# A change to a kernel

A Trainium2 kernel in raw Bass. Each change is traced through the code before it is run; then its result is given, and at the end why.

## The inputs

From the reference program:

~~~python
D_MODEL = 2048
BATCH = 1
SEQ = 256
DEPTH = 1
N_HEADS_MLA = 8
Q_LORA_RANK = 512
KV_LORA_RANK = 512
QK_NOPE_DIM = 128
QK_ROPE_DIM = 64
QK_HEAD_DIM = QK_NOPE_DIM + QK_ROPE_DIM
V_HEAD_DIM = 128
MLA_WIDTH = N_HEADS_MLA * V_HEAD_DIM
N_HEADS_SB = 8
SB_HEAD_DIM = 128
SB_WIDTH = N_HEADS_SB * SB_HEAD_DIM
D_FF = -(-8 * D_MODEL // (3 * 256)) * 256
D_IN = Q_LORA_RANK + KV_LORA_RANK + QK_ROPE_DIM + 3 * SB_WIDTH + 2 * D_MODEL
Q_BLOCK = 128
ROPE_THETA = 10000.0
EPS = 1e-6
D_MIX = D_MODEL
SSD_WIDTH = D_MIX // 2
ATT_WIDTH = D_MIX - SSD_WIDTH
SSD_HEAD_DIM = 64
SSD_HEADS = SSD_WIDTH // SSD_HEAD_DIM
SSD_GROUPS = 2
SSD_STATE = 128
SSD_CHUNK = 128
CONV_WIDTH = 4
CONV_CH = SSD_WIDTH + 2 * SSD_GROUPS * SSD_STATE
ATT_HEAD_DIM = 64
ATT_HEADS = ATT_WIDTH // ATT_HEAD_DIM
ATT_KV_HEADS = 4
ATT_GROUP = ATT_HEADS // ATT_KV_HEADS
KV_WIDTH = ATT_KV_HEADS * ATT_HEAD_DIM
CMP_BLOCK = 32
CMP_STRIDE = 16
CMP_HIDDEN = 256
SEL_BLOCK = 64
N_SELECT = 16
WINDOW = 512
def setup_inputs(seed=0):
    out = dict(first_inputs(seed))
    for name, value in second_inputs(seed + 1).items():
        if name != "x":
            out[name + "_2"] = value
    return out
def setup_inputs(seed=0):
    import zlib
    import numpy as np
    out = dict(_drawn_inputs(seed))
    spreads = {}
    factors = {'g_norm1': 5.475,
     'g_norm2': 3.36,
     'g_q_latent': 8.0,
     'g_kv_latent': 8.0,
     'g_q_head': 8.0,
     'g_k_head': 8.0,
     'conv_b_2': 48.924,
     'cmp_pe_k_2': 64.0,
     'cmp_pe_v_2': 22.94,
     'attn_norm_w_2': 8.0,
     'd_skip_2': 64.0,
     'ssd_norm_w_2': 27.791,
     'cmp_w1_k_2': 8.0,
     'cmp_w2_k_2': 8.0,
     'cmp_w1_v_2': 3.764,
     'cmp_w2_v_2': 2.865,
     'ffn_norm_w_2': 8.0}
    for name, (base, spread) in spreads.items():
        noise = np.random.default_rng([zlib.crc32(name.encode()), seed]).standard_normal(out[name].shape)
        drawn = base * np.exp(spread * noise) if base else spread * noise
        out[name] = jnp.asarray(drawn.astype(out[name].dtype))
    for name, factor in factors.items():
        out[name] = (out[name] * factor).astype(out[name].dtype)
    return out
~~~

## The kernel

This version passes the check below. Parts that the changes do not touch are left out, as marked.

~~~python
import numpy as np
import concourse.bass as bass
from concourse import mybir
F32 = mybir.dt.float32
F32R = mybir.dt.float32r
BF16 = mybir.dt.bfloat16
I32 = mybir.dt.int32
ALU = mybir.AluOpType
ACT = mybir.ActivationFunctionType
AX_X = mybir.AxisListType.X
P = 128
SEQ = 256
T = SEQ // P
D = 2048
KD = D // P
CW = 512
RAW, HI, LO = 4, 4, 2
ADA, ADA_K = 4, 2
# ... lines 19 to 23 left out
        self.sp = self.pe = self.act = self.dve = lambda eng, u, s: None
# ... lines 25 to 31 left out
class Gemm:
    def __init__(self, at, weights, k, n, lhs, cols=None, peeled=PEELED, k0=0):
        self.turn = None
        self.needs = None
        self.first_done = None
        self.beside = Beside()
        self.weights, self.n, self.lhs, self.k0 = weights, n, lhs, k0
        self.peeled = peeled
        self.S = k // 2
        self.col = cols or (lambda u: (CW * u, 2 * CW))
        self.w, self.c = at["w"], at["c"]
        at["w"] += n * self.S
        at["c"] += n
        self.hook_at = min(4, 3 * self.S // 4)
        assert self.S % 2 == 0 or n <= 2 * peeled
    def slots(self, u, j):
        for s in range(self.S):
            yield s, Count(self.w + u * self.S + s, 2 * self.S, j)
class Count:
    def __init__(self, first, per=0, j=None):
        self.first, self.per, self.j = first, per, j
    def __add__(self, n):
        return Count(self.first + n, self.per, self.j)
    def __sub__(self, n):
        return self + -n
    def __mod__(self, n):
        assert self.j is None or self.per % n == 0
        return self.first % n
    def times(self, n, of=1):
        assert self.j is None or self.per % of == 0
        return Count(self.first // of * n, self.per // of * n, self.j)
    @property
    def above_zero(self):
        assert self.j is None or self.first + self.per * PEELED > 0
        return self.j is not None or self.first > 0
    @property
    def value(self):
        return self.first if self.j is None else self.first + self.per * self.j
# ... lines 70 to 109 left out
def program(nc, A, out):
# ... lines 111 to 113 left out
    def place(name, at, shape, dt=F32):
# ... lines 115 to 121 left out
    XT = 57344
# ... lines 123 to 130 left out
    SM = 94208
    cols = place("cols", SM, [P])
# ... lines 133 to 161 left out
    ps = [nc.alloc_psum_tensor(f"ps{i}", [P, CW], F32) for i in range(8)]
# ... lines 163 to 175 left out
    raw_used, hi_ready, w_used = sem("raw_used"), sem("hi_ready"), sem("w_used")
    evac_done = sem("evac_done")
    ada_even, ada_block, ada_summed, ada_taken = (sem(f"ada_{n}") for n in ("even", "block", "summed", "taken"))
    turn_filled, turn_scaled = sem("turn_filled"), sem("turn_scaled")
    turn_hi, turn_lo = sem("turn_hi"), sem("turn_lo")
    start = sem("start_loaded")
    def wview(name):
        return A[name].rearrange("o (c p) n -> p (o c) n", p=P)
    at = dict(w=0, c=0)
    lhs_x = lambda part, k, t: (xt_lo if part else xt_hi)[:, k, t * P:(t + 1) * P]
    lhs_y = lambda part, k, t: (yt_lo if part else yt_hi)[:, k, t * P:(t + 1) * P]
    g_in = [Gemm(at, wview("w_in"), n, 16, lhs_x, peeled=8, k0=k0) for k0, n in ((0, 4), (4, 6), (10, 6))]
# ... lines 188 to 235 left out
    class Ada:
# ... lines 237 to 248 left out
        def load(self, sp, n=1):
            for v in range(self.loads, self.loads + n):
# ... lines 251 to 254 left out
                sp.dma_start(self.tile(v), wview("w_ada")[:, ADA_K * s:ADA_K * (s + 1), col:col + width]
                             ).then_inc(ada_first[v] if v < 2 * self.per else ada_loaded[v % ADA], 16)
            self.loads += n
        def multiply(self, dve, n=1):
            for v in range(self.slots, self.slots + n):
                b, s = divmod(v, self.per)
                width = self.blocks[b][1]
                rows = self.tile(v)
                if v < 2 * self.per:
                    dve.wait_ge(ada_first[v], 16)
                else:
                    dve.wait_ge(ada_loaded[v % ADA], 16 * ((v - 2 * self.per) // ADA) + 16)
                for k, part in enumerate((acc[:, b % 2, 0:width], acc_odd[:, 0:width])):
                    weight = ccol[:, ADA_K * s + k:ADA_K * s + k + 1]
                    if v >= 1:
                        dve.wait_ge((ada_even, ada_used)[k], v)
                    if s == 0:
                        if k == 0 and b > 1:
                            dve.wait_ge(ada_summed, b - 1)
                        if k == 1 and b > 0:
                            dve.wait_ge(ada_block, b)
                        ins = dve.tensor_scalar(part, rows[:, k, :], weight, None, ALU.mult)
                    else:
                        ins = dve.scalar_tensor_tensor(part, rows[:, k, :], weight, part, ALU.mult, ALU.add)
                    ins.then_inc((ada_even, ada_used)[k], 1)
                if s == self.per - 1:
                    dve.wait_ge(ada_used, v + 1)
                    part = acc[:, b % 2, 0:width]
                    dve.tensor_tensor(part, part, acc_odd[:, 0:width], ALU.add).then_inc(ada_block, 1)
            self.slots += n
# ... lines 285 to 306 left out
    ada = Ada()
    def sync_gemm(sp, g):
        def chunk(u, j, before):
            for s, w in g.slots(u, j):
                if j is None:
                    g.beside.sp(sp, u, s)
                if (w + (1 - RAW)).above_zero:
                    sp.wait_ge(raw_used, (w + (1 - RAW)).value)
                first, step = g.col(u)
                k = g.k0 + 2 * s
                src = halves(g, u)[:, k:k + 2, bass.ds(Count(first, step, j).value, CW)]
                sp.dma_start(raw[:, w % RAW, :, :], src).then_inc(loaded[w % RAW], 16)
        in_pairs(sp, g, chunk)
    def weights_high(act, w):
        act.wait_ge(loaded[w % RAW], (w.times(16, RAW) + 16).value)
        if (w + (1 - HI)).above_zero:
            act.wait_ge(w_used, (w + (1 - HI)).value)
        act.activation(w_hi[:, w % HI, :, :], raw[:, w % RAW, :, :], ACT.Copy).then_inc(hi_ready, 1)
    def weights_low(dve, w):
        dve.wait_ge(hi_ready, (w + 1).value)
        if (w + (1 - LO)).above_zero:
            dve.wait_ge(w_used, (w + (1 - LO)).value)
        dve.tensor_tensor(w_lo[:, w % LO, :, :], raw[:, w % RAW, :, :], w_hi[:, w % HI, :, :].bitcast(F32),
                          ALU.subtract).then_inc(raw_used, 1)
    def scalar_gemm(act, g, evac, carried=None, ahead=0):
        def hook(u, j):
            if evac:
                act.wait_ge(w_used, Count(g.w + (u + 1) * g.S, 2 * g.S, j).value)
                evac(Count(g.c + u, 2, j), u, j)
        def chunk(u, j, before):
            for s, w in g.slots(u, j):
                if s == g.hook_at and before and g.S != 2:
                    hook(u - 1, j)
                if g.turn and not before:
                    g.turn.high(act, s)
                if before or s >= ahead:
                    weights_high(act, w)
                if j is None:
                    if carried and not before and s == min(3, g.S - 1):
                        carried()
                    g.beside.act(act, u, s)
            if g.S == 2 and before:
                hook(u - 1, j)
        in_pairs(act, g, chunk)
        return lambda: hook(g.n - 1, None)
    def vector_gemm(dve, g, evac=None, carried=None, ahead=0):
        def hook(u, j):
            if evac:
                dve.wait_ge(w_used, Count(g.w + (u + 1) * g.S, 2 * g.S, j).value)
                evac(Count(g.c + u, 2, j), u, j)
        def chunk(u, j, before):
            for s, w in g.slots(u, j):
                if s == g.hook_at and before and g.S != 2:
                    hook(u - 1, j)
                if g.turn and not before:
                    if s == 0:
                        g.turn.scaled(dve, 0)
                    if s + 1 < g.S:
                        g.turn.scaled(dve, s + 1)
                    g.turn.low(dve, s)
                if before or s >= ahead:
                    weights_low(dve, w)
                if j is None:
                    if carried and not before and s == min(2, g.S - 1):
                        carried()
                    g.beside.dve(dve, u, s)
            if g.S == 2 and before:
                hook(u - 1, j)
        in_pairs(dve, g, chunk)
        return lambda: hook(g.n - 1, None)
    def tensor_gemm(pe, g, middle=None):
        def by_tokens(c, u, w):
            for t in range(T):
# ... lines 380 to 382 left out
                for s in (g.S - 2, g.S - 1):
# ... lines 384 to 395 left out
                    if t == 1:
                        mm.then_inc(w_used, 1)
# ... lines 398 to 400 left out
        def chunk(u, j, before):
# ... lines 402 to 405 left out
            for s, w in g.slots(u, j):
# ... lines 407 to 428 left out
                mm.then_inc(w_used, 1)
# ... lines 430 to 433 left out
    def keep_busy(pe, n, bank):
        for _ in range(n):
            pe.matmul(bank[:, :], ident16[:, :], ident16[:, None, :].broadcast_to([P, 4, P]), start=True, stop=True)
    turns = dict(n=0, split=0, low=0)
    class Turn:
# ... lines 439 to 445 left out
        def fill(self, pe, v):
            n = self.at + v
            if max(n - 2, self.at) > 0:
                pe.wait_ge(turn_scaled, max(n - 2, self.at))
            if self.after:
                self.after(pe, v)
            for k in range(2):
                for t in range(T):
                    mm = pe.transpose(ps_turn[n % 3][:, k * SEQ + t * P:k * SEQ + (t + 1) * P],
                                      self.src(2 * v + k, t), ident)
            mm.then_inc(turn_filled, 1)
        def ready(self, pe, v):
            if self.bias:
                pe.wait_ge(turn_lo, self.at_low + v + 1)
            else:
                pe.wait_ge(turn_scaled, self.at + v + 1)
        def scaled(self, dve, v):
# ... lines 463 to 472 left out
            last.then_inc(turn_scaled, 1)
        def low(self, dve, v):
# ... lines 475 to 483 left out
            elif self.scale is None:
                dve.tensor_tensor(self.lo[:, pair, :].rearrange("p a b -> p (a b)"), bank[:, :],
                                  self.hi[:, pair, :].rearrange("p a b -> p (a b)").bitcast(F32),
                                  ALU.subtract).then_inc(turn_scaled, 1)
            else:
# ... lines 489 to 492 left out
                last.then_inc(turn_scaled, 1)
        def high(self, act, v):
            n, pair = self.at + v, slice(2 * v, 2 * v + 2)
            bank = ps_turn[n % 3]
            if self.bias:
                act.wait_ge(turn_scaled, n + 1)
# ... lines 499 to 521 left out
    class Plain:
# ... lines 523 to 525 left out
        def tensor(self, pe):
            for v, (ins, _) in enumerate(self.units):
                n = self.at + v
                pe.wait_ge(turn_scaled, n - 2)
# ... lines 530 to 533 left out
        def vector(self, dve):
            for v, (_, copy) in enumerate(self.units):
                n = self.at + v
                dve.wait_ge(turn_filled, n + 1)
                copy(ps_turn[n % 3]).then_inc(turn_scaled, 1)
# ... lines 539 to 541 left out
    class Units:
# ... lines 543 to 545 left out
        def fill(self, pe, v):
            n = self.at + v
            pe.wait_ge(turn_scaled, n - 2)
            self.units[v][0](pe, ps_turn[n % 3]).then_inc(turn_filled, 1)
        def take(self, dve, v):
            n = self.at + v
            dve.wait_ge(turn_filled, n + 1)
            self.units[v][1](dve, ps_turn[n % 3]).then_inc(turn_scaled, 1)
# ... lines 554 to 612 left out
    BL = 3 * P
    H = 8
# ... lines 615 to 617 left out
    zs = place("zs", XT + 16384, [H, BL])
# ... lines 619 to 624 left out
    lat = [(place(f"lat{L}_hi", hi, [4, SEQ], F32R), place(f"lat{L}_lo", lo, [4, SEQ], F32R))
# ... lines 626 to 629 left out
    turn_lat = [latent_turn(0)]
# ... lines 631 to 637 left out
    turn_sb = Plain([sb_unit(d, c, u, s) for u in range(H // 2)
                     for d, c, s in ((qsb, Q0, sb_scale), (ksb, K0, 1.0))])
    z_filled, z_copied, z_abs, z_exp, z_log = (sem(f"z_{n}") for n in ("filled", "copied", "abs", "exp", "log"))
    z_even = sem("z_even")
    m_ready, neg_ready, arg_ready = sem("m_ready"), sem("neg_ready"), sem("arg_ready")
    tail_filled, a_ready = sem("tail_filled"), sem("a_ready")
    yb_filled, yb_hi, yb_lo = sem("yb_filled"), sem("yb_hi"), sem("yb_lo")
    gates_ready = sem("gates_ready")
    def keys_by_queries(pe, bank, lhs, rhs, start=True, stop=True):
        pe.matmul(bank[:, 0:SEQ], lhs(0), rhs(0, SEQ), start=start, stop=stop)
        return pe.matmul(bank[:, SEQ:BL], lhs(1), rhs(P, SEQ), start=start, stop=stop)
    def sb_tensor(pe):
        turn_sb.tensor(pe)
# ... lines 651 to 682 stand in the diff
                                 ALU.subtract).then_inc(neg_ready, 1)
# ... lines 684 to 712 stand in the diff
                act.wait_ge(z_copied, h + 1)
                act.activation(soft(h), zs[:, h, :], ACT.Abs).then_inc(z_even, 1)
                act.wait_ge(z_even, h // 2 + 1)
            else:
                act.wait_ge(z_abs, h // 2 + 1)
            act.activation(soft(h), soft(h), ACT.Exp, scale=-1.0).then_inc(z_exp, 1)
# ... lines 719 to 731 stand in the diff
        c0, c1 = ((GB0, NIN), (GA0, GB0))[i // 2]
        act.activation(proj[:, i % 2, c0:c1], proj[:, i % 2, c0:c1], ACT.Sigmoid).then_inc(gates_ready, 1)
    lat_sq = [place(f"lat_sq{i}", at_i, [CW]) for i, at_i in enumerate((197120, 199168, SCR + 4096, SCR + 6144))]
    rms_lat = Rms([proj[:, t, L * CW:(L + 1) * CW] for L in range(2) for t in range(T)], CW,
# ... lines 736 to 747 stand in the diff
    rope_k = proj[:, :, 512:1024].rearrange("p t (h d) -> p t h d", d=ROPE)
    rope_q_tmp = place("rope_q_tmp", SCR, [2, T, 8, 32])
    rope_k1 = place("rope_k1", SCR + 5120, [T, ROPE])
# ... lines 751 to 773 left out
    def small_vector(dve):
        dve.wait_ge(start_turned, 1)
        dve.tensor_copy(cols[:, :], ps_turn[0][:, 0:P]).then_inc(start_cols, 1)
# ... lines 777 to 796 left out
    def shift_columns(dve, vec, ks, gain):
        r = ROWS[gain][0]
        dve.wait_ge(ada_taken, ada.takes)
        dve.scalar_tensor_tensor(scol[:, 0, ks], acol[:, (vec + 1) * KD + ks.start:(vec + 1) * KD + ks.stop], 1.0,
                                 cols[:, r + ks.start:r + ks.stop], ALU.add, ALU.mult).then_inc(shifted, 1)
# ... lines 802 to 805 left out
    def gate_tensor(pe, i):
        pe.wait_ge(ada_taken, ada.sums)
# ... lines 808 to 830 left out
    def first_units(dve):
        for v in range(2):
# ... lines 833 to 835 left out
            last.then_inc(turn_scaled, 1)
        ada.take(dve, 1)
        shift_columns(dve, 0, slice(0, 4), "g1")
        dve.wait_ge(turn_scaled, 2)
# ... lines 840 to 854 left out
    def turn_x_scalar(act):
        act.wait_ge(shifted, 1)
        act.wait_ge(turn_scaled, 2)
# ... lines 858 to 875 left out
        g.beside.pe, g.beside.act, g.beside.dve = pe, act, dve
    g_in[0].needs = lambda pe, s: turn_x.ready(pe, s)
    g_in[1].needs = lambda pe, s: turn_x.ready(pe, 2 + s)
    g_in[2].needs = lambda pe, s: turn_x.ready(pe, 5 + s)
# ... lines 880 to 944 left out
    def evac_gate_b(c, u, j):
        col = Count(GB0 + CW * u, 2 * CW, j).value
        if u == 0 and j is None:
            nc.vector.wait_ge(gates_ready, 4)
            nc.vector.wait_ge(evac_done, g_ukv.c + g_ukv.n)
# ... lines 950 to 959 left out
    evac_uq = evac_scalar_to(lambda t, c: proj[:, t, bass.ds(Q0 + c, CW)])
# ... lines 961 to 963 left out
            act.activation(etmp[:, t * 64:(t + 1) * 64], proj[:, t, 1024:1088], ACT.Square,
                           accum_out=pesum[:, t:t + 1]).then_inc(sq_ready, 1)
    def head_square(act, i):
# ... lines 967 to 973 stand in the diff
        act.activation(sq_junk[:, i % 2, 0:w], src, ACT.Square,
                       accum_out=hstat[:, i // 16, 8 * t + h:8 * t + h + 1]).then_inc(sq_ready, 1)
    def heads_sums(dve):
        dve.wait_ge(sq_ready, T + 32)
        for t in range(T):
            dve.tensor_scalar(hs(1)[:, t, :], hs(1)[:, t, :], pesum[:, t:t + 1], None, ALU.add).then_inc(hn, 1)
# ... lines 980 to 996 left out
    def rope_key(dve):
# ... lines 998 to 1011 left out
        dve.tensor_tensor(x2, x2, t2, ALU.add).then_inc(roped_k, 1)
    def rope_queries(dve, step):
        wide = lambda a: a[:, :, None, :].broadcast_to([P, T, 8, 32])
# ... lines 1015 to 1021 stand in the diff
            dve.wait_ge(roped_q, 1)
            dve.tensor_tensor(t1, x2, wide(sin1), ALU.mult).then_inc(roped_q, 1)
            dve.tensor_tensor(t2, x1, wide(sin1), ALU.mult).then_inc(roped_q, 1)
        if step == 2:
# ... lines 1026 to 1028 left out
        if step == 3:
            dve.wait_ge(roped_q, 5)
            dve.tensor_tensor(x1, x1, t1, ALU.subtract).then_inc(roped_q, 1)
            dve.tensor_tensor(x2, x2, t2, ALU.add).then_inc(roped_q, 1)
    def qk_unit(dst, src, u, take):
        def fill(pe, bank):
            for k in range(2):
                for t in range(T):
                    mm = pe.transpose(bank[:, k * SEQ + t * P:k * SEQ + (t + 1) * P], src(t, 2 * u + k), ident)
            return mm
# ... lines 1039 to 1057 left out
    def mla_tensor(pe):
        pe.wait_ge(turn_scaled, turn_qk.at + 12)
        pe.wait_ge(ada_taken, ada.sums)
        pe.wait_ge(gate_rows, 1)
        pe.wait_ge(evac_done, g_psb.c + 3)
        for i in range(H + 4):
            if i < H:
                h = i
                if h == 2:
                    pe.wait_ge(evac_done, g_psb.c + 4)
# ... lines 1068 to 1133 left out
    def mla_scalar(act):
# ... lines 1135 to 1138 left out
        for i in range(H + 3):
# ... lines 1140 to 1148 left out
            if i >= 3:
                h = i - 3
                act.wait_ge(pt_filled, h + 1)
                act.activation(ptb[:, h % 2, :], pt_bank[h % 2][:, 0:BL], ACT.Copy).then_inc(pt_ready, 1)
# ... lines 1153 to 1158 left out
    g_pmla = Gemm(at, wview("w_proj_mla"), 8, 4, lhs_y, peeled=2)
    g_pmla.needs = lambda pe, s: pe.wait_ge(ya_lo, s + 1)
    merge_step = sem("merge_step")
    def evac_merge(c, u, j):
# ... lines 1163 to 1165 left out
        nc.vector.wait_ge(merge_step, Count(2 * u + 2, 4, j).value)
# ... lines 1167 to 1171 left out
    turn_m = Turn(lambda k, t: proj[:, t, GA0 + k * P:GA0 + (k + 1) * P], KD, xt_hi, xt_lo,
                  after=lambda pe, v: pe.wait_ge(evac_done, g_pmla.c + v // 2 + 1))
    g_out = Gemm(at, wview("w_out"), KD, 4, lhs_x, peeled=2)
    turned_beside(g_pmla, turn_m, {(2, 0): 0, (2, 1): 1, (3, 0): 2, (3, 1): 3})
    turned_beside(g_out, turn_m, {(0, 0): 4, (0, 1): 5, (0, 3): 6, (0, 4): 7})
    g_out.needs = turn_m.ready
# ... lines 1178 to 1180 left out
    def evac_residual(g, gate):
        first = res_n["n"]
        res_n["n"] += g.n * T if gate is not None else 0
        def evac(c, u, j):
            col = Count(CW * u, 2 * CW, j).value
            if gate is not None:
# ... lines 1187 to 1189 left out
                nc.vector.wait_ge(res_step, Count(first + 2 * u + 2, 4, j).value)
# ... lines 1191 to 1201 left out
    g_out.first_done, out_first = sem("out_first_tokens"), sem("out_first_added")
    def evac_out_last(dve):
        for t in range(T):
            if t == 0:
                dve.wait_ge(g_out.first_done, 1)
            else:
                dve.wait_ge(w_used, g_out.w + 4 * g_out.S)
# ... lines 1209 to 1212 left out
            dve.tensor_tensor(x[:, t, col], x[:, t, col], restmp[:, t, :], ALU.add).then_inc((out_first, evac_done)[t], 1)
# ... lines 1214 to 1224 left out
    def squares1(act, q):
        if q < 3:
            act.wait_ge(evac_done, g_out.c + q + 1)
        for t in range(T):
            if q == 3:
                act.wait_ge((out_first, evac_done)[t], (1, g_out.c + 4)[t])
# ... lines 1231 to 1241 left out
    def norm1_vector(dve):
        dve.wait_ge(sq1, 8)
        dve.tensor_reduce(total1, sums1, AX_X, ALU.add).then_inc(norm1, 1)
# ... lines 1245 to 1249 left out
    class Ffn:
        def __init__(self, name, w_gate, w_up, up0, w_down, scale, bias, gate, source=None, peeled=2):
            at_pair = lambda u: ((u % 2) * up0 + CW * (u // 2), CW)
            self.source = source
            after = lambda pe, v: pe.wait_ge(evac_done, (source or g_out).c + v // 2 + 1)
# ... lines 1255 to 1287 left out
            def down_needs(pe, s):
                pe.wait_ge(turn_scaled, self.at + min(s + 1, KF // 2))
# ... lines 1290 to 1312 left out
        def low(self, dve, pair):
            for v in range(2):
                n, m, k = self.unit(pair, v)
                dve.wait_ge(turn_hi, (m + 1).value)
                dve.tensor_tensor(ht_lo[:, bass.ds(k, 2), :].rearrange("p a b -> p (a b)"), ps_turn[v][:, :],
                                  ht_hi[:, bass.ds(k, 2), :].rearrange("p a b -> p (a b)").bitcast(F32),
                                  ALU.subtract).then_inc(turn_scaled, 1)
        def fill(self, pe, pair, c_end):
            pe.wait_ge(evac_done, c_end.value)
            for v in range(2):
                n, m, _ = self.unit(pair, v)
                pe.wait_ge(turn_scaled, (n - v).value)
                for k in range(2):
                    for t in range(T):
                        mm = pe.transpose(ps_turn[v][:, k * SEQ + t * P:k * SEQ + (t + 1) * P],
                                          hbuf[:, t, (2 * v + k) * P:(2 * v + k + 1) * P], ident)
                mm.then_inc(turn_filled, 1)
# ... lines 1330 to 1367 left out
        def tensor(self, pe):
            if not self.source:
                pe.wait_ge(evac_done, g_out.c + 3)
# ... lines 1371 to 1374 left out
            def middle(u, j):
                if u % 2 == 0 and (j is not None or u > 0):
                    self.fill(pe, Count(u // 2 - 1, 1, j), Count(self.g.c + u, 2, j))
# ... lines 1378 to 1381 left out
    w_f1 = wview("w_ffn_in")
    ffn1 = Ffn("ffn1", w_f1, w_f1, 5632, wview("w_ffn_out"),
               lambda k: scol[:, 0, k:k + 1], lambda k: acol[:, 3 * KD + k:3 * KD + k + 1], gt2, peeled=5)
    stations = [(g_in[0], u, s, (2 - s if u < 6 else 1 if u < 13 else 0)) for u in range(16) for s in range(2)]
# ... lines 1386 to 1393 stand in the diff
    stations += [(g_out, u, s, 1 if s < (7, 6, 6, 5)[u] else 0) for u in range(4) for s in range(8)]
    stations += [(ffn1.g, u, s, 1 if 1 <= u < 9 and s % 2 == 0 else 0) for u in range(10) for s in range(8)]
    ada_slots, ada_sums, ada_takes = {}, {}, {}
    total, done = 2 * ada.per, 2
    for i, (g, u, s, n) in enumerate(stations):
        total += n
        ada_slots[g, u, s] = n
        while total >= ada.per * (done + 1):
            later = [k[:3] for k in stations[i + 1:] if k[0] or k[2] == 0]
# ... lines 1403 to 1408 left out
    def ada_beside(g):
        sp0, pe0, dve0 = g.beside.sp, g.beside.pe, g.beside.dve
        def sp(eng, u, s):
# ... lines 1412 to 1425 left out
        g.beside.sp, g.beside.pe, g.beside.dve = sp, pe, dve
    def next_group(g, first_unit, ks, last):
# ... lines 1428 to 1441 left out
            if step(u, s) == 1:
                turn_x.scaled(eng, first_unit + 2)
        g.beside.pe, g.beside.act, g.beside.dve = pe, act, dve
# ... lines 1445 to 1474 stand in the diff
        if 2 <= 2 * u + s <= 5:
            rope_queries(eng, 2 * u + s - 2)
    g_ukv.beside.act, g_ukv.beside.dve = ukv_act, ukv_dve
# ... lines 1478 to 1502 left out
    def psb_dve(eng, u, s):
# ... lines 1504 to 1515 left out
        for v in FILLS.get(n - 1, ()):
            if v == 4:
                eng.wait_ge(turn_scaled, turn_qk.at + 4)
            if v >= 4:
                turn_qk.take(eng, v)
    g_psb.beside.pe, g_psb.beside.act, g_psb.beside.dve = psb_pe, psb_act, psb_dve
# ... lines 1522 to 1525 left out
        if (u, s) == (9, 5):
            gate_vector(eng, 1)
    def gate2_act(eng, u, s):
# ... lines 1529 to 1535 stand in the diff
        if (u, s) == (0, 0):
            turn_x_scalar(act)
        if (u, s) == (2, 0):
# ... lines 1539 to 1543 left out
    g_in[0].beside.act, g_in[0].beside.dve = front_act, front_dve
    out_pe, out_act = g_out.beside.pe, g_out.beside.act
# ... lines 1546 to 1553 left out
    g_out.beside.pe, g_out.beside.act = out_tensor, out_scalar
# ... lines 1555 to 1575 left out
    turn_a = Turn(lambda k, t: x[:, t, k * P:(k + 1) * P], KD, xt_hi, xt_lo, lambda k: rowcols("ga", k),
                  after=lambda pe, v: pe.wait_ge(evac_done, ffn1.down.c + v // 2 + 1))
# ... lines 1578 to 1590 left out
    ffn1.down.beside.pe, ffn1.down.beside.act, ffn1.down.beside.dve = down1_turns_pe, down1_turns_act, down1_turns_dve
# ... lines 1592 to 1594 left out
    g_b1.needs = turn_a.ready
# ... lines 1596 to 1604 left out
    g_b1.beside.act, g_b1.beside.dve = norm_a_act, norm_a_dve
# ... lines 1606 to 1609 left out
    def norm_a_scalar(act):
        act.wait_ge(evac_done, ffn1.down.c + 4)
# ... lines 1612 to 1648 left out
    def xbc_unit(u):
        def fill(pe, bank):
            for k in range(2):
                for t in range(T):
                    mm = pe.transpose(bank[:, k * SEQ + t * P:k * SEQ + (t + 1) * P],
                                      proj2[:, t, XBC + (2 * u + k) * P:XBC + (2 * u + k + 1) * P], ident)
            return mm
# ... lines 1656 to 1658 left out
    def xs_unit(t, m):
        def fill(pe, bank):
            for k in range(4):
                mm = pe.transpose(bank[:, k * P:(k + 1) * P], xc[:, 4 * m + k, t * P:(t + 1) * P], ident)
            return mm
        return fill, lambda dve, bank: dve.tensor_copy(xs[:, t, 512 * m:512 * (m + 1)], bank[:, :])
    def g_unit(g):
        def fill(pe, bank):
            return keys_by_queries(pe, bank, lambda kt: xc[:, 8 + g, kt * P:(kt + 1) * P],
                                   lambda a, z: xc[:, 10 + g, a:z])
        return fill, lambda dve, bank: dve.tensor_copy(gT[:, g, :], bank[:, 0:BL])
    def sums_fill(pe, bank):
        cum, after = const[:, C_CUM:C_CUM + P], const[:, C_AFTER:C_AFTER + P]
# ... lines 1672 to 1695 left out
    def seg_tensor(pe):
        for h in range(HS):
            yield seg_at(h)
            if h < 2:
                pe.wait_ge(turn_scaled, units.at + 13)
# ... lines 1701 to 1713 left out
            pe.matmul(b[:, 2 * P:BL], ident16[:, :], maskt, start=False, stop=True).then_inc(seg_filled, 1)
    def y_tensor(pe):
        for h in range(HS):
            yield seg_at(h) + 3
            if h == 0:
                pe.wait_ge(turn_scaled, units.at + 13)
# ... lines 1720 to 1735 left out
    def conv_vector(dve):
        for q in range(3):
            for n in range(16):
# ... lines 1739 to 1742 left out
                if j == 0:
                    dve.wait_ge(turn_scaled, units.at + c // 2 + 1)
                    dve.wait_ge(ssd_v, ssd_v_at["pad"])
                    dve.tensor_scalar(xc[:, c, :], src, w, None, ALU.mult).then_inc(conv, 1)
                else:
                    dve.wait_ge(conv, 16 * q + n - 3)
                    dve.scalar_tensor_tensor(xc[:, c, :], src, w, xc[:, c, :], ALU.mult, ALU.add).then_inc(conv, 1)
    def ssd_vector(dve):
# ... lines 1751 to 1753 left out
        dve.tensor_tensor(dtv[:, :, :], proj2[:, :, DT:DT + 16], bc(brd[:, 128:144]), ALU.add).then_inc(ssd_v, 1)
# ... lines 1755 to 1758 left out
        dve.scalar_tensor_tensor(dtv[:, :, :], dtv[:, :, :], 0.0, dtl[:, :, :], ALU.max, ALU.add).then_inc(ssd_v, 1)
# ... lines 1760 to 1766 left out
        for t in range(T):
            yield 46 + t
            dve.wait_ge(turn_scaled, units.at + 10)
# ... lines 1770 to 1775 left out
        for f in range(2):
# ... lines 1777 to 1779 left out
            for t in range(T):
                o = ys[:, t, 512 * f:512 * (f + 1)]
                dve.tensor_tensor(o, o, ps_y[t][:, :], ALU.add).then_inc(ssd_v, 1)
# ... lines 1783 to 1803 left out
    def decay_scalar(act):
# ... lines 1805 to 1809 left out
        for h in range(HS):
            yield seg_at(h) + 1
            act.wait_ge(seg_filled, h + 1)
            if h < 1:
                act.wait_ge(turn_scaled, units.at + 13)
# ... lines 1815 to 1831 left out
    def q_fill(src, u):
        def fill(pe, bank):
            for k in range(2):
                for t in range(T):
                    mm = pe.transpose(bank[:, k * SEQ + t * P:k * SEQ + (t + 1) * P],
                                      src[:, t, (2 * u + k) * P:(2 * u + k + 1) * P], ident)
            return mm
# ... lines 1839 to 1842 left out
    def flat_unit(n):
        i, pair = divmod(n, 2)
        c0 = (KC0, VC0)[i] + P * pair
        def fill(pe, bank):
            for k in range(2):
                for t in range(T):
                    mm = pe.transpose(bank[0:64, k * SEQ + t * P:k * SEQ + (t + 1) * P],
                                      proj2[:, t, c0 + 64 * k:c0 + 64 * (k + 1)], ident)
            return mm
# ... lines 1852 to 1901 left out
    g_oa.needs = turn_ys.ready
# ... lines 1903 to 1978 left out
    def k_unit(dst, c0):
        def fill(pe, bank):
            for k in range(2):
                for t in range(T):
                    mm = pe.transpose(bank[:, k * SEQ + t * P:k * SEQ + (t + 1) * P],
                                      proj2[:, t, c0 + k * P:c0 + (k + 1) * P], ident)
            return mm
# ... lines 1986 to 2019 left out
    def cs_unit(t):
        def fill(pe, bank):
            for n in range(8):
                a, i = n // 4, n % 4
                o = bank[:, 0:240].rearrange("p (a b i k) -> p a b i k", a=2, b=2, i=4)
                mm = pe.matmul(o[:, a, :, i, :], qu(4 * a + i)[:, t * P:(t + 1) * P], kcmp[:, a, :, :],
                               start=True, stop=True)
            return mm
# ... lines 2028 to 2032 left out
    def pcT_unit(t):
        def fill(pe, bank):
            for m in range(4):
                mm = pe.transpose(bank[:, m * P:(m + 1) * P],
                                  pc[:, t, 4 * m:4 * m + 4, :].rearrange("p n i -> p (n i)"), ident)
            return mm
# ... lines 2039 to 2120 left out
    def late_vector(dve):
        st = lambda i: cst[:, i, :].rearrange("p (t n) -> p t n", t=T)
        wide = lambda i: st(i)[:, :, :, None].broadcast_to([P, T, 16, 15])
        for v, name in enumerate(LATE):
# ... lines 2125 to 2135 left out
            if name == "qr3":
                yield 91
                dve.wait_ge(cmp_a, cmp_a_at["exp"])
                dve.tensor_reduce(st(1), cs[:, :, :, :], AX_X, ALU.add).then_inc(cmp_v, 1)
# ... lines 2140 to 2186 left out
    n_filled, n_max, n_exp, n_inv, n_ready = (sem(f"nsa_{n}") for n in ("filled", "max", "exp", "inverse", "ready"))
# ... lines 2188 to 2193 left out
    def nsa_tensor(pe):
        pe.wait_ge(turn_scaled, late_done["kw"])
        for i in range(UN + 5):
            if i == 1:
                pe.wait_ge(evac_done, g_oa.c + 3)
            if i == 3:
                pe.wait_ge(turn_scaled, late_done["pcT1"])
# ... lines 2201 to 2248 left out
    def nsa_vector(dve, evacuate):
# ... lines 2250 to 2252 left out
        dve.tensor_copy(mask3[:, SEQ:BL], maskq).then_inc(mask3_ready, 1)
        dve.wait_ge(mask3_ready, 3)
        for i in range(UN + 1):
# ... lines 2256 to 2259 left out
            if i < UN:
# ... lines 2261 to 2263 left out
                for t, (lo, up) in enumerate(SPAN):
                    dve.tensor_tensor_reduce(pb2[:, i % 4, lo:up], ps_s[i % 4][:, lo:up], mask3[:, lo:up], 1.0, -3.0e38,
                                             ALU.add, ALU.max, nst[:, 0, 2 * i + t:2 * i + t + 1]).then_inc(n_max, 1)
# ... lines 2267 to 2283 left out
    def nsa_scalar(act):
        for i in range(UN + 3):
# ... lines 2286 to 2293 left out
            if i >= 3:
# ... lines 2295 to 2298 left out
                act.activation(pt2[:, w % 4, :], ps_pt[w % 2][:, 0:BL], ACT.Copy).then_inc(npt_ready, 1)
# ... lines 2300 to 2302 left out
    g_ob.needs = lambda pe, s: pe.wait_ge(ya2_lo, 2 * s + 2)
# ... lines 2304 to 2315 left out
    g_ob.beside.act, g_ob.beside.dve = last_pair_act, last_pair_dve
# ... lines 2317 to 2344 left out
    ffn2.down.beside.act, ffn2.down.beside.dve = down2_squares, down2_gain
# ... lines 2346 to 2360 left out
    def final_norm(dve, t):
        dve.wait_ge(last_sq, 7 + t)
        dve.tensor_reduce(total[:, t:t + 1], sums[:, t, :], AX_X, ALU.add).then_inc(last_inv, 1)
# ... lines 2364 to 2371 left out
    def final_add(dve, t):
        bank = ps_gemm[2 * ((ffn2.down.c + 3) % 2) + t]
        dve.tensor_tensor(xq(t, 3), xq(t, 3), bank[:, :], ALU.add).then_inc(last_x, 1)
    def final_vector(dve):
# ... lines 2376 to 2378 left out
        dve.wait_ge(w_used, ffn2.down.w + 4 * ffn2.down.S)
# ... lines 2380 to 2384 left out
    def sp_end(sp):
        for t in range(T):
            for f, done in ((0, final0), (1, final)):
                sp.wait_ge(done, t + 1)
                sp.dma_start(out[0, t * P:(t + 1) * P, 1024 * f:1024 * (f + 1)], x[:, t, 1024 * f:1024 * (f + 1)]
                             ).then_inc(sem("out"), 16)
        sp.wait_ge(sem("out"), 64)
# ... lines 2392 to 2416 left out
    def w1_loads(q):
        q.wait_ge(turn_scaled, units.at + 12)
        for i, kv_ in enumerate("kv"):
            src = A[f"cmp_w1_{kv_}_2"].rearrange("o (u p) n -> p (o u) n", p=P)
            for f in range(4):
                q.wait_ge(w_used, g_b3.w + 14 + 12 * i + 3 * f)
                q.dma_start(w1[i][:, 4 * f:4 * f + 4, :], src[:, 4 * f:4 * f + 4, :]).then_inc(w1_loaded, 16)
    block = nc.Block()
    with block:
        @block.sync
        def _(sp):
            first_loads(sp)
# ... lines 2429 to 2435 stand in the diff
            sync_gemm(sp, g_out)
            sync_gemm(sp, ffn1.g)
            sync_gemm(sp, ffn1.down)
            sync_gemm(sp, g_b1)
            sync_gemm(sp, g_b3)
            sync_gemm(sp, g_oa)
            sync_gemm(sp, g_ob)
            sync_gemm(sp, ffn2.g)
            sync_gemm(sp, ffn2.down)
            sp_end(sp)
        @block.gpsimd
        def _(pool):
            ada.loads = 2 * ada.per
            pool.wait_ge(ada_used, 12)
            ada.load(pool, ada.per * (len(ada.blocks) - 2))
# ... lines 2451 to 2453 left out
        def _(act):
            start_scalar(act)
            last = scalar_gemm(act, g_in[0], evac_proj)
            scalar_gemm(act, g_in[1], None, last)
            scalar_gemm(act, g_in[2], None)
            rms_lat.scalar(act)
            turn_lat[0].scalar(act)
# ... lines 2461 to 2467 stand in the diff
            scalar_gemm(act, g_pmla, None, ahead=2)
            scalar_gemm(act, g_out, None, lambda: gate_load(act, 0, gt1))
            down = ffn1.scalar(act)
# ... lines 2471 to 2480 left out
        def _(dve):
# ... lines 2482 to 2487 left out
            ada.multiply(dve, 5)
            diag_vector(dve, rms_x.vector(dve))
            ada.multiply(dve, 1)
            row_vector(dve, 0, ps_gemm[3])
            first_units(dve)
            vector_gemm(dve, g_in[0], prepare_rest, ahead=1)
            last = vector_gemm(dve, g_in[1], evac_proj_more)
            vector_gemm(dve, g_in[2], evac_proj_more, last)()
            lat_vector(dve)
            ada.multiply(dve, 1)
# ... lines 2498 to 2504 stand in the diff
            merged = vector_gemm(dve, g_pmla, evac_merge, ahead=1)
            vector_gemm(dve, g_out, evac_out, merged)
            shift_columns(dve, 3, slice(0, KD), "g2")
            evac_out_last(dve)
            down = ffn1.vector(dve)
            vector_gemm(dve, g_b1, prepare_rest2, down)
            vector_gemm(dve, g_b3)
            nsa_vector(dve, vector_gemm(dve, g_oa, evac_oa))
            mixed = vector_gemm(dve, g_ob, evac_ob)
# ... lines 2514 to 2516 left out
        def _(pe):
            start_tensor(pe)
            small_tensor(pe)
            ada.sum(pe, 1)
            turn_x_tensor(pe)
            keep_busy(pe, 4, ps_gemm[2])
            ada.sum(pe, 1)
            keep_busy(pe, 10, ps_gemm[2])
            for g in g_in:
                tensor_gemm(pe, g)
            g_in2.tensor(pe, lambda: lat_tensor(pe))
            ada.sum(pe, len(ada_sums.get((None, 0, 0), ())))
# ... lines 2529 to 2536 stand in the diff
            tensor_gemm(pe, g_pmla)
            tensor_gemm(pe, g_out)
            ffn1.tensor(pe)
# ... lines 2540 to 2563 left out
~~~

## The check

Each version is built for the chip and then run in the instruction-level simulator with its race detector on. The run must end, and the outputs must be finite and agree with the reference within bounds. A version can fail by a data race, a semaphore race, a deadlock, NaN or inf, wrong values, a read of memory that it has not written, or a refusal by the build. The simulator fills memory that was never written with NaN and refuses most reads of bytes that still belong to an earlier tile.

## Change 1, to the kernel above

~~~diff
--- before.py
+++ after.py
@@ -651,32 +651,39 @@
         pe.wait_ge(masks_ready, 1)
         pe.wait_ge(ada_taken, ada.sums)
         for h in range(H):
-            pe.wait_ge(turn_scaled, turn_sb.at + (2 * (h // 2) + 2 if h < 5 else 8))
-            b = ps[h]
+            pe.wait_ge(turn_scaled, turn_sb.at + (2 * (h // 2) + 2 if h < 3 else 8))
+            b = score_bank(h)
             pe.matmul(b[:, 0:SEQ], ksb[:, h, 0:P], qsb[:, h, :], start=True, stop=False)
             pe.matmul(b[:, 0:P], ident16[:, :], maskz, start=False, stop=True)
             pe.matmul(b[:, SEQ:BL], ksb[:, h, P:SEQ], qsb[:, h, P:SEQ], start=True, stop=False)
             pe.matmul(b[:, SEQ:BL], ident16[:, :], maskz, start=False, stop=True).then_inc(z_filled, 1)
         pe.wait_ge(neg_ready, 2)
+        pe.wait_ge(z_copied, 2)
+        tensor_gemm(pe, g_uq0)
         pe.wait_ge(z_copied, H)
-        keep_busy(pe, 15, ps[H - 1])
         for h in range(H):
             pe.wait_ge(m_ready, h + 1)
-            b = ps[h]
+            if h >= 6:
+                pe.wait_ge(arg_ready, h - 3)
+            b = tail_bank(h)
             pe.matmul(b[:, 0:SEQ], neg_upto[:, :], soft(h)[:, 0:SEQ], start=True, stop=False)
             pe.matmul(b[:, P:SEQ], neg_ones[:, :], soft(h)[:, SEQ:BL], start=False, stop=True)
             pe.matmul(b[:, SEQ:BL], neg_upto[:, :], soft(h)[:, SEQ:BL], start=True, stop=True).then_inc(tail_filled, 1)
         for h in range(H):
             pe.wait_ge(a_ready, h + 1)
-            if h % 2 == 0:
-                pe.wait_ge(arg_ready, (h // 2 + 2 * (g_uq.c % 2)) % 4 + 1)
+            if h == 4:
+                pe.wait_ge(arg_ready, H)
             b = y_bank(h // 2)[:, (h % 2) * SEQ:(h % 2 + 1) * SEQ]
             v = lambda t: proj[:, t, V0 + h * P:V0 + (h + 1) * P]
             pe.matmul(b, v(0), zs[:, h, 0:SEQ], start=True, stop=False)
             mm = pe.matmul(b[:, P:SEQ], v(1), zs[:, h, SEQ:BL], start=False, stop=True)
             if h % 2:
                 mm.then_inc(yb_filled, 1)
-    y_bank = lambda u: ps[(u + 2 * (g_uq.c % 2)) % 4]
+    def bank_after(n):
+        return ps[(2 * (g_uq0.c % 2) + n) % 8]
+    score_bank = lambda h: bank_after(h)
+    tail_bank = lambda h: bank_after(2 + h if h < 6 else h - 2)
+    y_bank = lambda u: bank_after(2 + u)
     def sb_vector(dve):
         dve.memset(neg_ones[:, :], -1.0).then_inc(neg_ready, 1)
         dve.scalar_tensor_tensor(neg_upto[:, :], const[:, C_AFTER:C_AFTER + P], -1.0, ident, ALU.mult,
@@ -684,29 +691,31 @@
         turn_sb.vector(dve)
         for h in range(H):
             dve.wait_ge(z_filled, h + 1)
-            dve.tensor_copy(zs[:, h, :], ps[h][:, 0:BL]).then_inc(z_copied, 1)
+            dve.tensor_copy(zs[:, h, :], score_bank(h)[:, 0:BL]).then_inc(z_copied, 1)
             if h % 2:
                 dve.wait_ge(z_copied, h + 1)
                 dve.scalar_tensor_tensor(soft(h), zs[:, h, :], -1.0, zs[:, h, :], ALU.mult, ALU.max).then_inc(z_abs, 1)
-        ada.multiply(dve, 1)
-        weights_low(dve, Count(g_uq.w))
+        for s in range(2):
+            weights_low(dve, Count(g_uq0.w + s))
         for h in range(H):
             dve.wait_ge(z_log, h + 1)
             dve.wait_ge(z_copied, h + 1)
             dve.scalar_tensor_tensor(soft(h), zs[:, h, :], 0.0, soft(h), ALU.max, ALU.add).then_inc(m_ready, 1)
         for h in range(H):
             dve.wait_ge(tail_filled, h + 1)
-            dve.tensor_tensor(zs[:, h, :], zs[:, h, :], ps[h][:, 0:BL], ALU.add).then_inc(arg_ready, 1)
-        ada.multiply(dve, 2)
+            dve.tensor_tensor(zs[:, h, :], zs[:, h, :], tail_bank(h)[:, 0:BL], ALU.add).then_inc(arg_ready, 1)
+        weights_low(dve, Count(g_uq1.w))
+        ada.multiply(dve, 1)
         for u in range(H // 2):
             dve.wait_ge(yb_hi, u + 1)
             dve.tensor_tensor(yt_lo[:, 2 * u:2 * u + 2, :].rearrange("p a b -> p (a b)"), y_bank(u)[:, :],
                               yt_hi[:, 2 * u:2 * u + 2, :].rearrange("p a b -> p (a b)").bitcast(F32),
                               ALU.subtract).then_inc(yb_lo, 1)
+        ada.multiply(dve, 2)
     def sb_scalar(act):
         act.activation(epsc[:, 1:2], epsc[:, 0:1], ACT.Exp)
         for s in range(2):
-            weights_high(act, Count(g_uq.w + s))
+            weights_high(act, Count(g_uq0.w + s))
         act.wait_ge(turn_scaled, turn_sb.end)
         for h in range(H):
             if h % 2 == 0:
@@ -719,13 +728,18 @@
         for h in range(H):
             act.wait_ge(z_exp, h + 1)
             act.activation(soft(h), soft(h), ACT.Ln, bias=ones[:, 0:1]).then_inc(z_log, 1)
+        weights_high(act, Count(g_uq1.w))
         for h in range(H):
             act.wait_ge(arg_ready, h + 1)
             act.activation(zs[:, h, :], zs[:, h, :], ACT.Exp).then_inc(a_ready, 1)
+        weights_high(act, Count(g_uq1.w + 1))
         for u in range(H // 2):
             act.wait_ge(yb_filled, u + 1)
             act.activation(yt_hi[:, 2 * u:2 * u + 2, :].rearrange("p a b -> p (a b)"), y_bank(u)[:, :],
                            ACT.Copy).then_inc(yb_hi, 1)
+        act.wait_ge(w_used, g_uq0.w + 2)
+        act.wait_ge(tail_filled, H)
+        evac_uq(Count(g_uq0.c), 0, None)
     def gates_piece(act, i):
         if i == 0:
             act.wait_ge(evac_done, g_in2.c + 1)
@@ -736,12 +750,13 @@
                   lambda i: lat_sq[i][:, :], 8)
     turn_lat.append(latent_turn(1))
     lat_scaled = sem("lat_scaled")
-    g_uq = Gemm(at, wview("w_uq"), 4, 3, lambda part, k, t: lat[0][part][:, k, t * P:(t + 1) * P],
-                peeled=2)
+    lhs_lat = lambda part, k, t: lat[0][part][:, k, t * P:(t + 1) * P]
+    g_uq0 = Gemm(at, wview("w_uq"), 4, 1, lhs_lat, peeled=2)
+    g_uq1 = Gemm(at, wview("w_uq"), 4, 2, lhs_lat, cols=lambda u: (CW * (u + 1), 2 * CW), peeled=2)
     g_ukv = Gemm(at, wview("w_ukv"), 4, 4, lambda part, k, t: lat[1][part][:, k, t * P:(t + 1) * P],
                  peeled=2)
     g_psb = Gemm(at, wview("w_proj_sb"), 8, 4, lhs_y, peeled=2)
-    g_uq.needs, g_ukv.needs = turn_lat[0].ready, turn_lat[1].ready
+    g_uq0.needs, g_ukv.needs = turn_lat[0].ready, turn_lat[1].ready
     kv = place("kv", XT + 16384, [T, 2048])
     HQ, ROPE = 192, 64
     rope_q = proj[:, :, 0:512].rearrange("p t (h d) -> p t h d", d=ROPE)
@@ -967,7 +982,7 @@
         h, t = divmod(i % 16, T)
         src, w = (q4[:, t, h, :], HQ) if i < 16 else (k4[:, t, h, :], P)
         if i == 0:
-            act.wait_ge(evac_done, g_uq.c + g_uq.n)
+            act.wait_ge(evac_done, g_uq1.c + g_uq1.n)
         if i >= 16 and i % 4 == 0:
             act.wait_ge(evac_done, g_ukv.c + h // 2 + 1)
         act.wait_ge(sq_ready, T + i - 1)
@@ -1015,7 +1030,7 @@
         x1, x2 = rope_q[:, :, :, 0:32], rope_q[:, :, :, 32:64]
         t1, t2 = rope_q_tmp[:, 0], rope_q_tmp[:, 1]
         if step == 0:
-            dve.wait_ge(evac_done, g_uq.c + g_uq.n)
+            dve.wait_ge(evac_done, g_uq1.c + g_uq1.n)
             dve.tensor_tensor(rope_q[:, :, :, :], q4[:, :, :, P:HQ],
                               brd[:, 0:64][:, None, None, :].broadcast_to([P, T, 8, ROPE]), ALU.mult).then_inc(roped_q, 1)
         if step == 1:
@@ -1386,8 +1401,8 @@
     stations += [(g_in[1], u, s, (u < 4 or s < 2) * (u < 14)) for u in range(16) for s in range(3)]
     stations += [(g_in[2], u, s, 1 if s < 2 or u in (4, 10) else 0) for u in range(16) for s in range(3)]
     stations += [(None, 0, 0, 4)]
-    stations += [(g_uq, u, s, 1) for u in range(3) for s in range(2)]
-    stations += [(g_ukv, u, s, 1 if u in (0, 3) else 0) for u in range(4) for s in range(2)]
+    stations += [(g_uq1, u, s, 1) for u in range(2) for s in range(2)]
+    stations += [(g_ukv, u, s, 1 if u in (0, 1, 3) else 0) for u in range(4) for s in range(2)]
     stations += [(g_psb, u, s, 1 if 4 * u + s in (0, 1, 2, 3, 4, 5, 8) else 0) for u in range(4) for s in range(4)]
     stations += [(None, 0, 1, 7)]
     stations += [(g_pmla, u, s, 1 if s > (0, 0, 1, 1)[u] else 0) for u in range(4) for s in range(4)]
@@ -1445,30 +1460,31 @@
     next_group(g_in[0], 2, slice(4, 10), 28)
     next_group(g_in[1], 5, slice(10, 16), 43)
     def up_pe(eng, u, s):
-        if (u, s) == (0, 0):
+        if (u, s) == (0, 1):
             eng.wait_ge(lat_scaled, 4)
-        if u == 0:
-            turn_lat[1].fill(eng, s)
-        if (u, s) == (0, 1):
             eng.wait_ge(yb_lo, 4)
+            for v in range(2):
+                turn_lat[1].fill(eng, v)
     def up_act(eng, u, s):
         n = 2 * u + s
         if u == 1:
             turn_lat[1].high(eng, s)
         if n == 0:
             rope1_scalar(eng)
-        if 1 <= n <= 4:
+        if n in (1, 2):
             gates_piece(eng, n - 1)
-        if n == 5:
+        if n == 3:
             pe_squares(eng)
     def up_dve(eng, u, s):
         if u == 1:
             turn_lat[1].low(eng, s)
         if (u, s) == (1, 0):
             rope_key(eng)
-    g_uq.beside.pe, g_uq.beside.act, g_uq.beside.dve = up_pe, up_act, up_dve
+    g_uq1.beside.pe, g_uq1.beside.act, g_uq1.beside.dve = up_pe, up_act, up_dve
     def ukv_act(eng, u, s):
         n = 2 * u + s
+        if n < 2:
+            gates_piece(eng, n + 2)
         for i in ((), (), (0, 1, 2), (3, 4, 5), (6, 7, 8), (9, 10, 11), (12, 13), (14, 15))[n]:
             head_square(eng, i)
     def ukv_dve(eng, u, s):
@@ -1529,7 +1545,7 @@
         if (u, s) == (9, 7):
             gate_store(eng, 1)
     ffn1.g.beside.pe, ffn1.g.beside.dve, ffn1.g.beside.act = gate2_pe, gate2_dve, gate2_act
-    for g in g_in + [g_psb, g_uq, g_ukv, g_pmla, g_out, ffn1.g]:
+    for g in g_in + [g_psb, g_uq1, g_ukv, g_pmla, g_out, ffn1.g]:
         ada_beside(g)
     first_act, first_dve = g_in[0].beside.act, g_in[0].beside.dve
     def front_act(act, u, s):
@@ -2429,7 +2445,8 @@
             ada.load(sp, 2 * ada.per)
             for g in g_in:
                 sync_gemm(sp, g)
-            sync_gemm(sp, g_uq)
+            sync_gemm(sp, g_uq0)
+            sync_gemm(sp, g_uq1)
             sync_gemm(sp, g_ukv)
             sync_gemm(sp, g_psb)
             sync_gemm(sp, g_pmla)
@@ -2461,7 +2478,7 @@
             g_in2.copied(act)
             g_in2.scalar(act, lambda t: proj[:, t, 8192:NIN])
             sb_scalar(act)
-            up = scalar_gemm(act, g_uq, evac_uq, ahead=2)
+            up = scalar_gemm(act, g_uq1, lambda c, u, j: evac_uq(c, u + 1, j), ahead=2)
             up = scalar_gemm(act, g_ukv, evac_kv, up)
             scalar_gemm(act, g_psb, None, up)
             mla_scalar(act)
@@ -2498,7 +2515,7 @@
             first_latent_vector(dve)
             ada.take(dve, len(ada_takes.get((None, 0, 0), ())))
             sb_vector(dve)
-            vector_gemm(dve, g_uq, ahead=1)
+            vector_gemm(dve, g_uq1, ahead=1)
             vector_gemm(dve, g_ukv)
             vector_gemm(dve, g_psb, evac_gate_b)()
             mla_vector(dve)
@@ -2529,8 +2546,7 @@
             g_in2.turn(pe)
             pe.wait_ge(evac_done, g_in2.c + 1)
             sb_tensor(pe)
-            pe.wait_ge(yb_lo, 2)
-            tensor_gemm(pe, g_uq)
+            tensor_gemm(pe, g_uq1)
             tensor_gemm(pe, g_ukv)
             tensor_gemm(pe, g_psb)
             mla_tensor(pe)
~~~

### Trace

1. Hunks in order, the `ada_beside` loop apart.
 - `sb_tensor`: score threshold `h < 5` becomes `h < 3`; scores, tails and y move to `score_bank`, `tail_bank`, `y_bank`; `tensor_gemm(pe, g_uq0)` replaces `keep_busy`; new `arg_ready` waits.
 - `sb_vector`: two `weights_low` early, one after the args, `ada.multiply` calls reordered.
 - `sb_scalar`: `weights_high` for `g_uq1.w` and `+ 1`, then the evacuation of `g_uq0`.
 - Gemm split: `g_uq` (n=3) becomes `g_uq0` (n=1) and `g_uq1` (n=2, shifted columns).
 - `head_square` and `rope_queries`: `evac_done` target renamed.
 - `stations`: ada slots redistributed.
 - `up_*`, `ukv_act`: both turn fills at (0,1); gate pieces 2 and 3 move to `g_ukv`.
 - Block bodies: sync, scalar, vector and tensor calls; `pe.wait_ge(yb_lo, 2)` removed.

2. Numbers of the split. `Gemm(at, ..., 4, n, ...)` has S = 2. The old gemm took 6 weight slots and 3 units; the new ones take 2+4 slots and 1+2 units, so later counts are unchanged. `g_uq1.c + g_uq1.n` equals the old `g_uq.c + g_uq.n`. Columns: unit 0 reads 0; `CW * (u + 1)` gives 512 and 1024, together 1536 = 8·192. The evacuation passes `u + 1`, so destinations match. The body of `in_pairs` is left out; the assertion `self.S % 2 == 0 or ...` accepts n=1.

3. Bank layout. The units before are 3·16 plus `g_in2`, which the wait `g_in2.c + 1` shows as one unit, so `g_uq0.c` is 49 if nothing else is counted, odd. Then `bank_after(n)` is `ps[(2 + n) % 8]`. The old `y_bank` and its `yb_lo` waits fit gemm pairs in ps[0..3]. The list `ps_turn` is not printed; the old `h < 5` threshold on `ps[h]` fits turn banks ps[5..7], with ps[4] apart.

4. Do the scores overwrite a turn bank that DVE still copies from? h=0,1,2 go to ps[2], ps[3], ps[4] with thresholds at+2, at+2, at+4. h=3 goes to ps[5] with `turn_sb.at + 8`, when all eight copies are done. h=6,7 go to ps[0], ps[1]. The new `h < 3` is exactly the shifted boundary. ps[4] is covered by `pe.wait_ge(ada_taken, ada.sums)`.

5. Does `g_uq0` overwrite live scores? It writes `bank_after(0)` and `bank_after(1)`, the scores of h=0,1. `pe.wait_ge(z_copied, 2)` means both were copied. No tail or y uses offsets 0 or 1, so the sums survive until evacuation.

6. Tails. After `z_copied, H`, h=0..5 use offsets 2..7. h=6 uses offset 4, held before by tail 2, and waits `arg_ready` 3; h=7 uses offset 5, held by tail 3, and waits 4. DVE makes each arg from `tail_bank(h)` before its increment. Both close exactly, with no spare count.

7. y sums use offsets 2, 3, 4, 5. h=0 follows `a_ready` 1; ACT issued that exp after `arg_ready` 1, so tail 0 was read. h=2 on offset 3 follows `a_ready` 3, so tail 1 was read. h=4 waits `arg_ready` 8, covering tails 2, 6, 3 and 7. The second head of a bank starts with `start=True`; the Trainium skill (PSUM) says that clears bits, not data, and the first head's group is complete, so its data stands.

8. Deadlock around `g_uq0`? PE has issued every score first, so DVE can finish all eight copies and reach `weights_low(g_uq0.w + s)`. ACT did both `weights_high` at the start of `sb_scalar`. With LO = 2 the second low part needs `w_used >= g_uq0.w`, the end of the preceding gemm. PE gets both slots, runs, and goes on to the tails. DVE's m loop needs only ACT's logs. No cycle.

9. Order of weight slots, w = `g_uq0.w`. High on ACT: w, w+1, then w+2 before the exps, w+3 after, then `ahead=2` skips these two. Low on DVE: w, w+1, w+2, then `ahead=1` skips w+2. Low of w+2 needs `w_used >= w + 1`, given by `g_uq0`. High of w+2 and w+3 needs at most `w_used >= w`. The raw loads ask `raw_used >= w - 1` and `w`. None skipped or repeated, so `hi_ready` and `raw_used` stay in step.

10. Evacuation of `g_uq0`. `evac_uq` writes `proj[:, t, Q0 + c]`, columns Q0..Q0+511. Who still reads these? The turn_sb transposes ended before `turn_scaled, turn_sb.end`, which ACT waited for. If `soft` lies there (its placement is left out), its last readers are the tail matmuls, and `act.wait_ge(tail_filled, H)` precedes. V0 is read by the y matmuls; q, k and v are three 1024-wide blocks, and the write reaches only Q0+1535 even with `g_uq1`. `w_used, g_uq0.w + 2` guards the PSUM read.

11. `g_uq1` on PE without `yb_lo, 2`: unit 0 uses the other gemm pair, offsets 6 and 7, last read as tails 4 and 5; PE saw `arg_ready` 8 at h=4. Unit 1 returns to offsets 0 and 1, read by ACT's evacuation in `sb_scalar`, which increments `evac_done` without waiting on later PE work. The wait in `tensor_gemm` is among left-out lines, but is the ordinary two-pair reuse. `g_uq1` has no `needs`, but PE already passed `turn_lat[0].ready` for both slots in `g_uq0`.

12. y banks are now ps[4..7], the ada and turn banks, so first reuse matters. Both `turn_lat[1].fill` calls follow `eng.wait_ge(yb_lo, 4)` and `lat_scaled` 4 at (0,1). `yb_lo` u follows `yb_hi` u on the same bank, so both reads are finished. Can an ada sum reach ps[4] earlier? Totals by station: 16, 48, 80, 114, 118. Blocks end at 112 (in `g_in[2]` at (14,1)) and at 120, station `g_uq1` (0,1), whose sum is in `stations[i + 1:]`, at (1,0) or after. Block 112 has five stations before `g_uq1` opens; the exact offset is left out, and only an offset past those five would land unguarded at (0,0).

13. Ada total: old 6+4, new 4+6, both reaching 128 at the end of `g_ukv`. `sb_vector` still multiplies 1+2. None of its slots starts a block (114..117, s = 2..5), so no wait on `ada_summed` arises from the move.

14. Beside work. ACT high and DVE low of `turn_lat[1]` run at u=1, after PE filled at (0,1). Gate pieces 0,1 run at n=1,2 and pieces 2,3 at `g_ukv` n=0,1, so `gates_ready` reaches 4 before `evac_gate_b`. `pe_squares` at n=3 precedes `head_square` at n=2 of `g_ukv`. The carried evacuation runs at s=1 of `g_ukv` u=0, so `evac_done` for `g_uq1` comes before `head_square` waits on it. The waits inside `rope_key` are left out; its place in `up_dve` is kept.

15. Weighing. No certain fault was met. The riskiest new access is `turn_lat[1].fill` into banks that now hold y sums, closed by `eng.wait_ge(yb_lo, 4)`; next are tails 6 and 7, closed by `arg_ready, h - 3`. What remains is unseen: `in_pairs` with one unit and the ada sum offset. The forecast is a pass, with a PSUM race as the likeliest alternative.

Verdict before the run: it passes the check (chance of passing: 84 in 100).

### Result

The version passed the check. It also gave the right result on a Trainium2 chip.

## Why change 1 passed

A near version failed with a data race:

~~~text
PsumBankConflict: PSUM bank conflict (core 0): PE WRITE(ps5) and the earlier DVE READ(ps5) both use PSUM bank 5, partitions 0-31, and nothing orders them: the earlier instruction is DVE instruction #525 and engine PE is only synchronized with DVE instructions through #524.
Prior Instruction I-6456 : DVE TensorScalarPtr wait:S[turn_filled]>=16 out=[dt.float32@ksb_100_set+1024:[[2048, 128], [1, 512]]] in=[dt.float32@ps5_set:[[512, 128], [1, 512]], 1] op0=AluOpType.mult reverse0=False op1=AluOpType.bypass reverse1=False apply_transpose=False is_tensor_scalar_addr=False is_scalar_tensor_tensor=False is_tensor_tensor_scan=False negate_second_output=False  update:S[turn_scaled]++1
[cut]
~~~

From that version to this one:

~~~diff
--- before.py
+++ after.py
@@ -652,5 +652,5 @@
         pe.wait_ge(ada_taken, ada.sums)
         for h in range(H):
-            pe.wait_ge(turn_scaled, turn_sb.at + (2 * (h // 2) + 2 if h < 5 else 8))
+            pe.wait_ge(turn_scaled, turn_sb.at + (2 * (h // 2) + 2 if h < 3 else 8))
             b = score_bank(h)
             pe.matmul(b[:, 0:SEQ], ksb[:, h, 0:P], qsb[:, h, :], start=True, stop=False)
~~~

The place most easily broken is the first score write into a bank that DVE still copies a turn unit from. With `g_uq0.c` odd, `score_bank(h)` is `ps[2 + h]` for the first heads, so h=3 lands on ps5. The line that keeps it right is `if h < 3 else 8`: from h=3 on, PE waits for all eight copies.

The near version kept `h < 5`. Its message names a PE write to ps5 against a DVE read waiting on `turn_filled` 16. That makes n = 15, and `ksb` offset 1024 makes it unit 5, so `turn_sb.at` is 10 and ps5 is `ps_turn[0]`. The copy raises `turn_scaled` to 16.

PE at h=3 had asked only for `turn_sb.at + 4` = 14. Its strongest earlier wait, `n - 2` in `Plain.tensor` for unit 7, gives 15, likely the "#524" of the message. h=4 on the next bank asked 16; if ps6 is `ps_turn[1]`, unit 6 needs 17 (likely short too, not run).

The rule is in the message and in the Trainium skill's PSUM page: two engines on one bank and quadrant must be ordered.

The trace in hindsight. The forecast was right. Step 4 decided it: it placed h=3 on ps[5] with the `turn_sb.at + 8` wait, and called `h < 3` "exactly the shifted boundary". Step 3 guessed the parity and the turn banks from left-out lists; the message confirms ps5 as a turn bank and the odd parity.

Step 8 is false in "DVE's m loop needs only ACT's logs": it also waits `dve.wait_ge(z_copied, h + 1)`, which DVE's own earlier copies raise, so no cycle follows. Step 13 lists four slots for `sb_vector`'s three multiplies: of 114..117 the first belongs to the `ada.multiply(dve, 1)` that the block runs before `sb_vector`, so its own are 115..117 (s = 3..5), and still none starts a block.

Recounted and standing: ada totals 16, 48, 80, 114, 118, tail waits 3 and 4. Steps 2, 10, 12 and 14 rest partly on left-out lines (`in_pairs`, column starts, the ada sum offset, beside waits). The pass settles these doubts for the simulator; the chip run gave the right result.

To carry over. When a change rotates which PSUM banks a loop writes, recompute the loop index at which it first enters banks another engine still reads, and move every wait threshold written in terms of that index.
